# A change to a kernel

A Trainium2 kernel in Tile for eight cores. Each change is traced through the code before it is run; then its result is given, and at the end why.

## The reference

~~~python
import jax, jax.numpy as jnp
from jax import lax
import numpy as np
D_MODEL = 1024
BATCH = 1
SEQ = 1024
DEPTH = 1
SB_HEADS = 8
SB_HEAD_DIM = 64
SB_WIDTH = SB_HEADS * SB_HEAD_DIM
Q_BLOCK = 128
HG_HEADS = 4
HG_KEY_DIM = 128
HG_VAL_DIM = 128
HG_KEY_WIDTH = HG_HEADS * HG_KEY_DIM
HG_WIDTH = HG_HEADS * HG_VAL_DIM
HG_CHUNK = 64
MIX_WIDTH = SB_WIDTH + HG_WIDTH
FFN_HIDDEN = -(-8 * D_MODEL // (3 * 256)) * 256
IN_SIZES = (SB_WIDTH, SB_WIDTH, SB_WIDTH, HG_KEY_WIDTH, HG_KEY_WIDTH,
            HG_WIDTH, HG_WIDTH, D_MODEL, D_MODEL)
IN_WIDTH = sum(IN_SIZES)
EPS = 1e-6
kernel_name = "stickbreaking_hgrn2_gated_hybrid_block"
def rms_norm(x, g):
    xf = x.astype(jnp.float32)
    y = xf * lax.rsqrt(jnp.mean(xf * xf, axis=-1, keepdims=True) + EPS)
    return (y * g.astype(jnp.float32)).astype(x.dtype)
def split_cols(t, sizes):
    idx, acc = [], 0
    for s in sizes[:-1]:
        acc += s
        idx.append(acc)
    return jnp.split(t, idx, axis=-1)
def stick_breaking_attention(q, k, v):
    seq = q.shape[2]
    scale = SB_HEAD_DIM ** -0.5
    outs = []
    for blk in range(seq // Q_BLOCK):
        t0 = blk * Q_BLOCK
        end = t0 + Q_BLOCK
        qb, kb, vb = q[:, :, t0:end], k[:, :, :end], v[:, :, :end]
        z = jnp.einsum('bhtd,bhsd->bhts', qb, kb).astype(jnp.float32) * scale
        t_idx = t0 + jnp.arange(Q_BLOCK)[:, None]
        s_idx = jnp.arange(end)[None, :]
        causal = s_idx < t_idx
        sp = jnp.where(causal, jax.nn.softplus(z), 0.0)
        rest = lax.cumsum(sp, axis=3, reverse=True) - sp
        w = jnp.where(causal, jnp.exp(jax.nn.log_sigmoid(z) - rest), 0.0)
        outs.append(jnp.einsum('bhts,bhsd->bhtd', w.astype(vb.dtype), vb))
    return jnp.concatenate(outs, axis=2)
def hgrn2_mixer(q_in, f_in, i_in, g_in, lb, norm_g):
    B, S, _ = q_in.shape
    n_chunks = S // HG_CHUNK
    f = lb + (1.0 - lb) * jax.nn.sigmoid(f_in.astype(jnp.float32))
    log_f = jnp.log(f)
    key = 1.0 - f
    q = jax.nn.silu(q_in.astype(jnp.float32))
    val = i_in.astype(jnp.float32)
    def to_chunks(t):
        return t.reshape(B, n_chunks, HG_CHUNK, HG_HEADS, -1).transpose(1, 0, 3, 2, 4)
    mask = jnp.tril(jnp.ones((HG_CHUNK, HG_CHUNK), dtype=bool))[:, :, None]
    def step(state, xs):
        qc, kc, vc, gc = xs
        b = jnp.cumsum(gc, axis=2)
        diff = b[:, :, :, None, :] - b[:, :, None, :, :]
        decay = jnp.exp(jnp.where(mask, diff, -jnp.inf))
        attn = jnp.einsum('bhtk,bhsk,bhtsk->bhts', qc, kc, decay)
        o_intra = jnp.einsum('bhts,bhsv->bhtv', attn, vc)
        o_inter = jnp.einsum('bhtk,bhkv->bhtv', qc * jnp.exp(b), state)
        b_last = b[:, :, -1:, :]
        new_state = jnp.exp(b_last[:, :, 0, :])[..., None] * state + \
            jnp.einsum('bhsk,bhsv->bhkv', kc * jnp.exp(b_last - b), vc)
        return new_state, o_intra + o_inter
    s0 = jnp.zeros((B, HG_HEADS, HG_KEY_DIM, HG_VAL_DIM), jnp.float32)
    _, o = lax.scan(step, s0, (to_chunks(q), to_chunks(key), to_chunks(val), to_chunks(log_f)))
    o = o.transpose(1, 0, 3, 2, 4).reshape(B, S, HG_HEADS, HG_VAL_DIM)
    o = rms_norm(o, norm_g)
    gate = jax.nn.silu(g_in.astype(jnp.float32)).reshape(B, S, HG_HEADS, HG_VAL_DIM)
    return (o * gate).reshape(B, S, HG_WIDTH).astype(q_in.dtype)
def hybrid_layer(x, norm1_g, w_in, q_norm_g, k_norm_g, lb, hg_norm_g, w_branch, w_out,
                 norm2_g, w_gate, w_up, w_down):
    B, S, _ = x.shape
    xn = rms_norm(x, norm1_g)
    proj = xn @ w_in
    q_sb, k_sb, v_sb, q_hg, f_hg, i_hg, g_hg, gate_sb, gate_hg = split_cols(proj, IN_SIZES)
    def heads(t):
        return t.reshape(B, S, SB_HEADS, SB_HEAD_DIM).transpose(0, 2, 1, 3)
    q = rms_norm(heads(q_sb), q_norm_g)
    k = rms_norm(heads(k_sb), k_norm_g)
    o_sb = stick_breaking_attention(q, k, heads(v_sb))
    o_sb = o_sb.transpose(0, 2, 1, 3).reshape(B, S, SB_WIDTH)
    o_hg = hgrn2_mixer(q_hg, f_hg, i_hg, g_hg, lb, hg_norm_g)
    y_sb = o_sb @ w_branch[:SB_WIDTH]
    y_hg = o_hg @ w_branch[SB_WIDTH:]
    mixed = jax.nn.sigmoid(gate_sb) * y_sb + jax.nn.sigmoid(gate_hg) * y_hg
    h = x + mixed @ w_out
    hn = rms_norm(h, norm2_g)
    ffn = (jax.nn.silu(hn @ w_gate) * (hn @ w_up)) @ w_down
    return h + ffn
def setup_float32(seed: int = 0) -> dict:
    key = jax.random.key(0)
    ks = jax.random.split(key, 13)
    n = jax.random.normal
    f32 = jnp.float32
    return {
        "x": n(ks[0], (BATCH, SEQ, D_MODEL), f32),
        "norm1_g": 1.0 + 0.02 * n(ks[1], (DEPTH, D_MODEL), f32),
        "w_in": n(ks[2], (DEPTH, D_MODEL, IN_WIDTH), f32) * D_MODEL ** -0.5,
        "q_norm_g": 1.0 + 0.02 * n(ks[3], (DEPTH, SB_HEAD_DIM), f32),
        "k_norm_g": 1.0 + 0.02 * n(ks[4], (DEPTH, SB_HEAD_DIM), f32),
        "lb_table": 0.5 * n(ks[5], (DEPTH + 1, HG_KEY_WIDTH), f32),
        "hg_norm_g": 1.0 + 0.02 * n(ks[6], (DEPTH, HG_VAL_DIM), f32),
        "w_branch": n(ks[7], (DEPTH, MIX_WIDTH, D_MODEL), f32) * SB_WIDTH ** -0.5,
        "w_out": n(ks[8], (DEPTH, D_MODEL, D_MODEL), f32) * D_MODEL ** -0.5,
        "norm2_g": 1.0 + 0.02 * n(ks[9], (DEPTH, D_MODEL), f32),
        "w_ffn_gate": n(ks[10], (DEPTH, D_MODEL, FFN_HIDDEN), f32) * D_MODEL ** -0.5,
        "w_ffn_up": n(ks[11], (DEPTH, D_MODEL, FFN_HIDDEN), f32) * D_MODEL ** -0.5,
        "w_ffn_down": n(ks[12], (DEPTH, FFN_HIDDEN, D_MODEL), f32) * FFN_HIDDEN ** -0.5,
    }
def reference_float32(x, norm1_g, w_in, q_norm_g, k_norm_g, lb_table, hg_norm_g, w_branch, w_out,
              norm2_g, w_ffn_gate, w_ffn_up, w_ffn_down):
    lower_bounds = jnp.cumsum(jax.nn.softmax(lb_table.astype(jnp.float32), axis=0), axis=0)
    h = x
    for layer in range(DEPTH):
        h = hybrid_layer(h, norm1_g[layer], w_in[layer], q_norm_g[layer], k_norm_g[layer],
                         lower_bounds[layer], hg_norm_g[layer], w_branch[layer], w_out[layer],
                         norm2_g[layer], w_ffn_gate[layer], w_ffn_up[layer], w_ffn_down[layer])
    return h
_drawn_inputs = setup_float32
def setup_float32(seed=0):
    import zlib
    import numpy as np
    out = dict(_drawn_inputs(seed))
    spreads = {}
    factors = {'norm1_g': 3.997,
     'q_norm_g': 23.23,
     'k_norm_g': 32.13,
     'lb_table': 2.899,
     'hg_norm_g': 8.0,
     'norm2_g': 12.999}
    for name, (base, spread) in spreads.items():
        noise = np.random.default_rng([zlib.crc32(name.encode()), seed]).standard_normal(out[name].shape)
        drawn = base * np.exp(spread * noise) if base else spread * noise
        out[name] = __import__('jax').numpy.asarray(drawn.astype(out[name].dtype))
    for name, factor in factors.items():
        out[name] = (out[name] * factor).astype(out[name].dtype)
    return out
def setup_inputs():
    return {k: jnp.asarray(v).astype(jnp.bfloat16) for k, v in setup_float32(0).items()}
def reference(**inputs):
    out = reference_float32(**{k: v.astype(jnp.float32) for k, v in inputs.items()})
    return jax.tree.map(lambda v: v.astype(jnp.bfloat16), out)
~~~

## The kernel

This version passes the check below. Parts that the changes do not touch are left out, as marked.

~~~python
import numpy as np
from contextlib import ExitStack
import concourse.bass as bass
import concourse.tile as tile
from concourse import mybir
from concourse.libnrt import PhysicalAddress, logical_to_physical_core_id
from concourse.replica_groups import get_dma_mask_from_physical
F32 = mybir.dt.float32
F16 = mybir.dt.float16
BF = mybir.dt.bfloat16
U8 = mybir.dt.uint8
AF = mybir.ActivationFunctionType
OP = mybir.AluOpType
AX = mybir.AxisListType
G8 = [list(range(8))]
EPS = 1e-6
HID = 2816
def input_shard_spec():
    return {}
def _consts():
    i = np.arange(128)
    ident = np.eye(128, dtype=np.float16)
    lstrict = (i[:, None] > i[None, :]).astype(np.float16)
    ones = np.ones((128, 128), np.float16)
    f16 = np.stack([ident, lstrict, ones], axis=1)
    masks = []
    for lv in range(8):
        if lv == 0:
            m = i[:, None] == i[None, :]
        else:
            c = 1 << (lv - 1)
            same = (i[:, None] // (2 * c)) == (i[None, :] // (2 * c))
            m = same & ((i[:, None] // c) % 2 == 0) & ((i[None, :] // c) % 2 == 1)
        masks.append(m)
    u8 = np.stack(masks, axis=1).astype(np.uint8)
    return f16, u8
def kernel(tc, ins, outs):
    nc = tc.nc
    out = outs[0]
    V, S, P, T, D = nc.vector, nc.scalar, nc.gpsimd, nc.tensor, nc.sync
# ... lines 41 to 44 left out
    cu_d = nc.inline_tensor(cu8, name="c_u8")
    par = np.arange(8) % 2
    par_d = nc.inline_tensor(np.stack([1 - par, par], axis=1).astype(np.float32), name="c_par")
    vh4 = (V.partition_id() % 2) * 4
    vbase = (vh4, 4 - vh4)
# ... lines 50 to 56 left out
    dbase = (dh, 512 - dh)
    x_in = ins["x"][0]
    w_in = ins["w_in"][0].rearrange("(k p) n -> p k n", p=128)
    w_br = ins["w_branch"][0].rearrange("(k p) n -> p k n", p=128)
    w_o = ins["w_out"][0].rearrange("(k p) n -> p k n", p=128)
    w_g = ins["w_ffn_gate"][0].rearrange("(k p) n -> p k n", p=128)
    w_u = ins["w_ffn_up"][0].rearrange("(k p) n -> p k n", p=128)
    w_d = ins["w_ffn_down"][0].rearrange("(k p) n -> p k n", p=128)
    NPRE = 3
    with ExitStack() as top:
        pp = top.enter_context(tc.sbuf_pool(name="persist", bufs=1))
        ps = top.enter_context(tc.psum_pool(name="ps", bufs=1))
        def mm(shape=(128, 512), dt=F32):
            return ps.tile(list(shape), dt, name="mm", tag="mm", bufs=3)
        def hgp(shape=(128, 4, 128), dt=F32):
            return ps.tile(list(shape), dt, name="hgp", tag="hgp", bufs=2)
        def tp(shape, dt):
            return ps.tile(list(shape), dt, name="tp", tag="tp", bufs=1)
        def acc(shape):
            return ps.tile(list(shape), F32, name="acc", tag="acc", bufs=2)
        cf = pp.tile([128, 3, 128], F16, name="cf")
        cm = pp.tile([128, 8, 128], U8, name="cm")
        ident, lstrict, ones = cf[:, 0, :], cf[:, 1, :], cf[:, 2, :]
        identb = pp.tile([128, 128], BF, name="identb")
        nhalf = pp.tile([128, 16], F32, name="nhalf")
        V.memset(nhalf[:], -0.5)
        wz = pp.tile([128, 512], BF, name="wz")
        V.memset(wz[:], 0.0)
        wt = pp.tile([128, 16], F32, name="wt")
        S.activation(wt[:], nhalf[:], AF.Tanh)
        wp = acc([128, 512])
        T.matmul(wp[:, 0:128], lhsT=wz[:, 0:128], rhs=wz[:, bass.ds(tslot, 128)], start=True, stop=True)
        V.memset(wt[:, bass.ds(vh4, 1)], 0.0)
        for i in range(14):
            T.matmul(wp[:], lhsT=wz[:, 0:128], rhs=wz[:], start=True, stop=True)
        xown = pp.tile([128, 1024], BF, name="xown")
        wbr = pp.tile([128, 8, 1024], BF, name="wbr")
        wo = pp.tile([128, 8, 1024], BF, name="wo")
        osend = pp.tile([128, 8, 64], BF, name="osend")
        orecv = pp.tile([128, 8, 64], BF, name="orecv")
        xs = pp.tile([128, 8, 3, 128], F16, name="xs")
        xr = pp.tile([128, 8, 3, 128], F16, name="xr")
        Es = pp.tile([128, 128], BF, name="Es")
        Er = pp.tile([128, 8, 128], BF, name="Er")
        msk = pp.tile([128, 2], F32, name="msk")
        scr = pp.tile([1, 128], BF, name="scr")
        vecs = pp.tile([128, 24], BF, name="vecs")
        vecf = pp.tile([128, 32], F32, name="vecf")
        ngb = pp.tile([128, 128], BF, name="ngb")
        wgt = [pp.tile([128, 8, 512], BF, name=f"wgt{c}", tag=f"wgt{c}") for c in range(NPRE)]
        wup = [pp.tile([128, 8, 512], BF, name=f"wup{c}", tag=f"wup{c}") for c in range(NPRE)]
        def rms_pow(dst, ssq, n, width):
            V.tensor_scalar(dst, ssq, 1.0 / n, EPS, op0=OP.mult, op1=OP.add)
            return P.tensor_tensor(out=dst, in0=dst, in1=nhalf[:, 0:width], op=OP.pow)
        with tc.sbuf_pool(name="early", bufs=1) as pe, tc.sbuf_pool(name="ph1", bufs=1) as p1, tc.sbuf_pool(name="work", bufs=2) as wk, ExitStack() as ph1x:
            wtok = pe.tile([128, 8, 192], BF, name="wtok")
            wqf = pe.tile([128, 8, 256], BF, name="wqf")
            wig = pe.tile([128, 8, 256], BF, name="wig")
            wgs = pe.tile([128, 8, 256], BF, name="wgs")
            xr_ = [p1.tile([128, 8, 512], BF, name=f"xr{hf}", tag=f"xr{hf}") for hf in range(2)]
            S.dma_start(out=vecs[:, 0:8], in_=ins["norm1_g"][0].rearrange("(k p) -> p k", p=128))
            S.dma_start(out=wqf[:, :, 128:256], in_=w_in[:, :, bass.ds(2048 + (spid // 2) * 128, 128)])
            S.dma_start(out=cf[:], in_=cf_d[:])
            for r in range(2):
                P.dma_start(out=vecs[:, 19 + r:20 + r], in_=ins["lb_table"][r, bass.ds((ppid // 2) * 128, 128)].rearrange("(p o) -> p o", o=1))
            for hf in range(2):
                P.dma_start(out=vecs[64 * hf:64 * hf + 64, 16:17], in_=ins["q_norm_g"][0].rearrange("(p o) -> p o", o=1))
                P.dma_start(out=vecs[64 * hf:64 * hf + 64, 17:18], in_=ins["k_norm_g"][0].rearrange("(p o) -> p o", o=1))
            def ldx(sl):
                for kq in range(2):
                    D.dma_start(out=xr_[sl][:, 4 * kq:4 * kq + 4, :], in_=x_in[bass.ds(dbase[sl], 512), kq * 512:kq * 512 + 512], transpose=True)
            ldx(0)
            D.dma_start(out=wqf[:, :, 0:128], in_=w_in[:, :, bass.ds(1536 + h * 128, 128)])
            for j, base in enumerate((0, 512, 1024)):
                D.dma_start(out=wtok[:, :, j * 64:(j + 1) * 64], in_=w_in[:, :, bass.ds(base + pid * 64, 64)])
            ldx(1)
# ... lines 133 to 148 left out
            def after(later, earlier, why):
                tc.add_manual_dep(later.ins, earlier.ins.name, mybir.DependencyInfo(mybir.DependencyClass.Sync, mybir.DependencyReason.DATA), reason=why)
            def issue(pieces):
                for dst, src in pieces:
                    d = D.dma_start(out=dst, in_=src)
                    if len(done) >= 3:
                        after(d, done[-3], "pace")
                    done.append(d)
# ... lines 157 to 159 left out
            xT = pp.tile([128, 2, 8, 512], BF, name="xT", tag="xT")
            rstd = p1.tile([128, 8], F32, name="rstd")
            rb = pe.tile([128, 2, 512], F32, name="rb")
# ... lines 163 to 167 left out
            def xprep(hf):
                for k in range(8):
                    with (tc.issue_after(dgl[0].ins) if hf else ExitStack()):
                        V.tensor_scalar(xT[:, hf, k, :], xr_[hf][:, k, :], g1[:, k:k + 1], None, op0=OP.mult)
            def stats(hf):
                sq = pe.tile([128, 8, 512], BF, name="sq", tag="sq")
                for q in range(4):
                    xs_ = xr_[hf][:, 2 * q:2 * q + 2, :]
                    if q % 2 == 0 or (hf == 1 and q == 1):
                        S.activation(sq[:, 2 * q:2 * q + 2, :], xs_, AF.Square)
                    else:
                        with (tc.issue_after(dgl[0].ins) if hf else ExitStack()):
                            V.tensor_tensor(out=sq[:, 2 * q:2 * q + 2, :], in0=xs_, in1=xs_, op=OP.mult)
                pss = tp((128, 512), F32)
                for k in range(8):
                    if hf == 0:
                        for _ in range(5 if k == 4 else 1):
                            T.matmul(wp[:], lhsT=wz[:, 0:128], rhs=wz[:], start=True, stop=True)
                    for b in range(4):
                        cs = T.matmul(pss[:, b:b + 1], lhsT=sq[:, k, b * 128:(b + 1) * 128], rhs=ones[:, 0:1],
                                      start=b == 0 and k == 0, stop=b == 3 and k == 7)
                csl.append(cs)
                pw_.append(rms_pow(rstd[:, 4 * hf:4 * hf + 4], pss[:, 0:4], 1024, 4))
                dg = pe.tile([128, 4, 128], F16, name="dg", tag="dg")
                for b in range(4):
                    d = V.tensor_scalar(dg[:, b, :], ident, rstd[:, 4 * hf + b:4 * hf + b + 1], None, op0=OP.mult)
                dgl.append(d)
                prb = tp((128, 512), F32)
                pr = T.matmul(prb[:], lhsT=ones, rhs=dg[:].rearrange("p b f -> p (b f)"), start=True, stop=True)
                prl.append(pr)
                S.activation(rb[:, hf, :], prb[:], AF.Copy)
            omlb = vecf[:, 22:24]
            gqk = vecf[:, 21:22]
            def lbprep():
                V.tensor_copy(vecf[:, 19:21], vecs[:, 19:21])
                lt = vecf[:, 24:25]
                V.tensor_tensor(out=lt, in0=vecf[:, 20:21], in1=vecf[:, 19:20], op=OP.subtract)
                S.activation(lt, lt, AF.Tanh, scale=0.5)
                V.tensor_scalar(vecf[:, 22:23], lt, 0.25, 0.25, op0=OP.mult, op1=OP.add)
                V.tensor_scalar(vecf[:, 23:24], vecf[:, 22:23], -1.0, None, op0=OP.mult)
                V.tensor_scalar(vecf[:, 25:26], vecf[:, 22:23], -1.0, 1.0, op0=OP.mult, op1=OP.add)
            fT = p1.tile([128, 512], F32, name="fT")
            Kd = p1.tile([128, 512], F16, name="Kd")
            Qd = p1.tile([128, 512], F16, name="Qd")
            ig = p1.tile([128, 4, 256], F16, name="ig")
            last_th = []
            def fq():
# ... lines 215 to 224 left out
                fin = pe.tile([128, 512], F32, name="fin", tag="fin")
                qsg = pe.tile([128, 512], F32, name="qsg", tag="qsg")
                qraw = pe.tile([128, 512], F32, name="qraw", tag="qraw")
# ... lines 228 to 235 left out
            def igproj():
                for jj in range(2):
                    pt = acc((128, 2, 256))
                    for j in range(2):
                        for k in range(8):
                            T.matmul(pt[:, j, :], lhsT=xT[:, 0, k, (2 * jj + j) * 128:(2 * jj + j) * 128 + 128], rhs=wig[:, k, :],
                                     start=k == 0, stop=k == 7)
                    for j in range(2):
                        S.activation(ig[:, 2 * jj + j, :], pt[:, j, :], AF.Copy, scale=rstd[:, 2 * jj + j:2 * jj + j + 1])
            def gates(hf):
                for j in range(2):
                    pg = acc((128, 512))
                    for k in range(8):
                        T.matmul(pg[:], lhsT=wgs[:, k, j * 128:(j + 1) * 128], rhs=xT[:, hf, k, :], start=k == 0, stop=k == 7)
                    V.tensor_tensor(out=xs[:, bass.ds(vbase[hf], 4), j, :], in0=pg[:].rearrange("p (s f) -> p s f", s=4), in1=rb[:, hf, :].rearrange("p (s f) -> p s f", s=4), op=OP.mult)
            At = p1.tile([128, 4, 128], BF, name="At")
            Tt = [fT[:]]
            def levels(hooks):
                for lv in range(8):
# ... lines 255 to 263 left out
                    if lv > 0:
# ... lines 265 to 273 left out
                        nT = p1.tile([128, m], F32, name=f"T_{lv}")
# ... lines 275 to 279 left out
                    elif lv == 7:
                        S.activation(At[0:64, :, 64:128], pa[0:64, :, 64:128], AF.Copy)
                    elif lv == 6:
                        for i in range(2):
                            S.activation(At[64 * i:64 * i + 32, :, 64 * i + 32:64 * i + 64], pa[64 * i:64 * i + 32, :, 64 * i + 32:64 * i + 64], AF.Copy)
                    else:
                        V.copy_predicated(At[:], mb, pa[:])
            vq = p1.tile([128, 8, 192], F16, name="vq")
            qn = pe.tile([128, 8, 64], F16, name="qn")
            kn = pe.tile([128, 8, 64], F16, name="kn")
            qT = p1.tile([64, 1024], F16, name="qT")
            kT = p1.tile([64, 1024], F16, name="kT")
            rq = p1.tile([128, 8], F32, name="rq")
            rk = p1.tile([128, 8], F32, name="rk")
            def tokmm(hf):
                for b in range(4 * hf, 4 * hf + 4):
                    pt = hgp((128, 192)) if b == 3 else mm((128, 192))
                    for k in range(8):
                      with tc.issue_after(fql[0].ins):
                        T.matmul(pt[:], lhsT=xT[:, hf, k, (b % 4) * 128:(b % 4) * 128 + 128], rhs=wtok[:, k, :],
                                 start=k == 0, stop=k == 7)
                    S.activation(vq[:, bass.ds(sbase[hf] + b % 4, 1), :].rearrange("p o f -> p (o f)"), pt[:], AF.Copy, scale=rstd[:, b:b + 1])
            def toknorm(hf):
                bsl = slice(4 * hf, 4 * hf + 4)
                bs = slice(hf * 512, hf * 512 + 512)
                j2 = pe.tile([128, 4, 128], BF, name="j2", bufs=2)
                ss2 = pe.tile([128, 8], F32, name="ss2", bufs=2)
                t = tp([64, 2, 4, 128], F16)
                S.activation(j2[:], vq[:, bsl, 0:128], AF.Square)
                V.tensor_reduce(out=ss2[:].rearrange("p (a b) -> p b a", a=2), in_=j2[:].rearrange("p b (a f) -> p b a f", a=2), op=OP.add, axis=AX.X)
                rms_pow(rk[:, bsl], ss2[:, 4:8], 64, 4)
                rms_pow(rq[:, bsl], ss2[:, 0:4], 64, 4)
                V.tensor_tensor(out=kn[:, bsl, :], in0=vq[:, bsl, 64:128], in1=rk[:, bsl].unsqueeze(2).to_broadcast([128, 4, 64]), op=OP.mult)
                t = tp([64, 2, 4, 128], F16)
                for i in range(4):
                    T.transpose(t[:, 1, i, :], kn[:, 4 * hf + i, :], ident)
                S.activation(kT[:, bs], t[:, 1].rearrange("p a b -> p (a b)"), AF.Copy)
                V.tensor_tensor(out=qn[:, bsl, :], in0=vq[:, bsl, 0:64], in1=rq[:, bsl].unsqueeze(2).to_broadcast([128, 4, 64]), op=OP.mult)
                for i in range(4):
                    T.transpose(t[:, 0, i, :], qn[:, 4 * hf + i, :], ident)
                V.tensor_scalar(qT[:, bs], t[:, 0].rearrange("p a b -> p (a b)"), gqk[0:64], None, op0=OP.mult)
            sp, nl = {}, {}
            last_sp = [None]
            spa = [p1.tile([128, 4096], BF, name=f"spa{b}", tag=f"xr{b}") for b in range(2)] + [p1.tile([128, 1024], BF, name="spc")]
            spb = [spa[b // 4][:, b % 4 * 1024:b % 4 * 1024 + 1024] for b in range(9)]
            place = {}
            for (H, i), (b, o, n) in {(0, 0): (0, 0, 512), (0, 1): (1, 0, 384), (0, 3): (1, 768, 128), (0, 2): (2, 0, 256),
                                      (1, 6): (2, 512, 256), (1, 5): (3, 0, 384), (1, 7): (3, 768, 128), (1, 4): (4, 0, 512),
                                      (1, 3): (5, 0, 512), (1, 2): (6, 0, 512), (1, 1): (7, 0, 512), (1, 0): (8, 0, 512)}.items():
                place[H, i] = (spb[b][:, o:o + n], spb[b][:, o + n:o + 2 * n])
            def scores(H):
                for i in range(4 * H + 3, -1, -1):
                    t0 = max(512 * H, 128 * i)
                    n = 512 * H + 512 - t0
                    z = mm()
                    T.matmul(z[:, 0:n], lhsT=kT[:, i * 128:(i + 1) * 128], rhs=qT[:, t0:t0 + n],
                             start=True, stop=True)
                    sp[H, i], nl[H, i] = place[H, i]
                    with tc.issue_after(last_th[-1].ins):
                        S.activation(sp[H, i][:], z[:, 0:n], AF.Softplus)
                    last_sp[0] = S.activation(nl[H, i][:], z[:, 0:n], AF.Softplus, scale=-1.0)
                    if t0 == 128 * i:
                        P.affine_select(out=sp[H, i][:, 0:128], in_=sp[H, i][:, 0:128], pattern=[[1, 128]],
                                        compare_op=OP.is_gt, fill=0.0, base=0, channel_multiplier=-1)
                        P.affine_select(out=nl[H, i][:, 0:128], in_=nl[H, i][:, 0:128], pattern=[[1, 128]],
                                        compare_op=OP.is_gt, fill=30000.0, base=0, channel_multiplier=-1)
            stats(0)
            xprep(0)
            lbprep()
            fq()
            tokmm(0)
            V.tensor_copy(identb[:], ident)
            stats(1)
            xprep(1)
            with tc.issue_after(pw_[1].ins):
                P.memset(Er[:, 0, 0:1], 0.0)
                P.memset(xs[:, :, 2, :], 0.0)
# ... lines 357 to 359 left out
            xoT = pp.tile([128, 8, 128], BF, name="xoT")
            toT = tp((128, 8, 128), BF)
            for k in range(8):
                T.transpose(toT[:, k, :], xown[:, k * 128:(k + 1) * 128], identb[:])
            S.activation(xoT[:], toT[:], AF.Copy)
            gat = pe.tile([128, 4, 128], F32, name="gat", tag="qsg")
            def gatprep():
                last_th.append(S.activation(gat[:], ig[:, :, 128:256], AF.Tanh, scale=0.5))
                V.scalar_tensor_tensor(gat[:], gat[:], 1.0, ig[:, :, 128:256], op0=OP.add, op1=OP.mult)
                V.scalar_tensor_tensor(gat[:], gat[:], 0.25, ngb[:].unsqueeze(1).to_broadcast([128, 4, 128]), op0=OP.mult, op1=OP.mult)
# ... lines 370 to 372 left out
            scores(0)
            kt = tp([128, 4, 128], F16)
            for j in range(4):
                T.transpose(kt[:, j, :], Kd[:, j * 128:(j + 1) * 128], ident)
            ktS = wk.tile([128, 4, 128], F16, name="ktS", bufs=1)
            V.tensor_copy(ktS[:], kt[:])
            pS = hgp()
            for j in range(4):
                T.matmul(pS[:, j, :], lhsT=ktS[:, j, :], rhs=ig[:, j, 0:128], start=True, stop=True)
            ohg = hgp()
            St = [p1.tile([128, 128], F32, name=f"St{j}") for j in range(3)]
            Sb = None
            for j in range(4):
                T.matmul(ohg[:, j, :], lhsT=At[:, j, :], rhs=ig[:, j, 0:128], start=j == 0, stop=False)
                if Sb is not None:
                    T.matmul(ohg[:, j, :], lhsT=Qd[:, j * 128:(j + 1) * 128], rhs=Sb[:], start=False, stop=False)
                if j == 0:
                    V.tensor_copy(St[0][:], pS[:, 0, :])
                else:
                    V.scalar_tensor_tensor(St[j][:] if j < 3 else Es[:], St[j - 1][:], Tt[0][:, j:j + 1], pS[:, j, :], op0=OP.mult, op1=OP.add)
                if j < 3:
                    Sb = wk.tile([128, 128], BF, name="Sb")
                    P.tensor_copy(Sb[:], St[j][:])
            scores(1)
            cc = ph1x.enter_context(tc.collective(replica_groups=G8, shared_outs=[Er[:], xr[:], orecv[:]], sems=3))
            inc = cc.remote_dma_broadcast_einops(Er[:], Es[:], remote_sem=cc.sems[0], repeat="R p f -> S p R f")
            cc.wait_inc(cc.sems[0], inc, acquire=[Er[:]])
            osb = acc([128, 8, 64])
            first = [True]
            def weights(H, hook=None):
                A = None
                for i in range(4 * H + 3, -1, -1):
                    t0 = max(512 * H, 128 * i)
                    n = 512 * H + 512 - t0
                    pw = mm()
                    T.matmul(pw[:, 0:n], lhsT=ident, rhs=nl[H, i][:], start=True, stop=False)
                    T.matmul(pw[:, 0:n], lhsT=lstrict, rhs=sp[H, i][:], start=False, stop=A is None)
                    if A is not None:
                        an = A.shape[1]
                        T.matmul(pw[:, n - an:n], lhsT=ones, rhs=A[:], start=False, stop=True)
                    w = wk.tile([128, 512], F16, name="w")
                    with tc.issue_after(last_sp[0].ins):
                        S.activation(w[:, 0:n], pw[:, 0:n], AF.Exp, scale=-1.0)
                    if i > 0:
                        if A is None:
                            A = sp[H, i]
                        else:
                            nA = wk.tile([128, n], BF, name=f"A{n}")
                            an = A.shape[1]
                            V.tensor_tensor(out=nA[:, n - an:n], in0=A[:], in1=sp[H, i][:, n - an:n], op=OP.add)
                            if an < n:
                                V.tensor_copy(nA[:, 0:n - an], sp[H, i][:, 0:n - an])
                            A = nA
                    if i == 0 and H == 1:
                        hook()
                    for j in range(n // 128):
                        tb = t0 // 128 + j
                        T.matmul(osb[:, tb, :], lhsT=w[:, j * 128:(j + 1) * 128], rhs=vq[:, i, 128:192],
                                 start=first[0], stop=(H == 1 and i == 0 and j == n // 128 - 1))
                        first[0] = False
            gates(0)
            gates(1)
            Tc = p1.tile([128, 4], F32, name="Tc")
            P.tensor_copy(Tc[:, 0:1], msk[:, 1:2])
            for j in range(1, 4):
                P.tensor_tensor(out=Tc[:, j:j + 1], in0=Tc[:, j - 1:j], in1=Tt[0][:, j - 1:j], op=OP.mult)
            QE = p1.tile([128, 512], F16, name="QE")
            for j in range(4):
                V.tensor_scalar(QE[:, j * 128:(j + 1) * 128], Qd[:, j * 128:(j + 1) * 128], Tc[:, j:j + 1], None, op0=OP.mult)
            for j in range(4):
                emm = T.matmul(ohg[:, j, :], lhsT=QE[:, j * 128:(j + 1) * 128], rhs=Er[:, bass.ds(tslot, 1), :].rearrange("p o f -> p (o f)"), start=False, stop=j == 3)
            wx = pp.tile([128, 2, 8, 512], BF, name="wx", tag="xT")
            wgt.append(wx[:, 0])
            wup.append(wx[:, 1])
            extra = []
            for a, src in enumerate((w_g, w_u)):
                extra += [(wx[:, a, 4 * i:4 * i + 4, :], src[:, 4 * i:4 * i + 4, 512 * NPRE:512 * NPRE + 512]) for i in range(2)]
            with tc.issue_after(emm.ins):
                weights(0)
            osq = pe.tile([128, 4, 128], F32, name="osq", tag="fin")
            ssh = p1.tile([128, 4], F32, name="ssh")
            rsh = p1.tile([128, 4], F32, name="rsh")
            hsq = S.activation(osq[:], ohg[:], AF.Square)
            V.tensor_reduce(out=ssh[:], in_=osq[:], op=OP.add, axis=AX.X)
            rms_pow(rsh[:], ssh[:], 512, 4)
            V.tensor_tensor(out=gat[:], in0=gat[:], in1=ohg[:], op=OP.mult)
            hx = V.tensor_tensor(out=xs[:, bass.ds(vh4, 4), 2, :], in0=gat[:], in1=rsh[:].unsqueeze(2).to_broadcast([128, 4, 128]), op=OP.mult)
            inc = cc.remote_dma_broadcast_einops(xr[:].rearrange("p r j f -> p r (j f)"), xs[:].rearrange("p r j f -> p r (j f)"),
                                                 remote_sem=cc.sems[1], rearrange="R p S f -> S p R f")
            cc.wait_inc(cc.sems[1], inc, acquire=[xr[:]])
            ohs = pp.tile([128, 4, 128], F16, name="ohs")
            ohT = pp.tile([128, 4, 128], F16, name="ohT")
            ohc = []
            def hgrows():
                xh = xr[:, :, 2, :].rearrange("p (h r) f -> p h r f", r=2)
                V.tensor_tensor(out=ohs[:], in0=xh[:, :, 0, :], in1=xh[:, :, 1, :], op=OP.add)
                t2 = tp([128, 4, 128], F16)
                for j in range(4):
                    T.transpose(t2[:, j, :], ohs[:, j, :], ident)
                ohc.append(V.tensor_copy(ohT[:], t2[:]))
            with tc.issue_after(emm.ins), tc.issue_after(hsq.ins):
                weights(1, hgrows)
            oc = ohc[0]
            with tc.issue_after(oc.ins):
                V.tensor_copy(osend[:], osb[:])
            for j in (1, 0):
                th = S.activation(xr[:, :, j, :], xr[:, :, j, :], AF.Tanh, scale=0.5)
            with tc.issue_after(th.ins):
                S.activation(wt[:], nhalf[:], AF.Silu)
            inc = cc.remote_dma_broadcast_einops(orecv[:], osend[:], remote_sem=cc.sems[2], rearrange="R p S f -> S p R f")
            cc.wait_inc(cc.sems[2], inc, acquire=[orecv[:]])
            sent = cc.last_trigger
        with tc.sbuf_pool(name="ph2w", bufs=1, reuse_waits="tile") as p2w, tc.sbuf_pool(name="ph2", bufs=1, reuse_waits="tile") as p2:
            wgt += [p2w.tile([128, 8, min(512, HID - 512 * c)], BF, name=f"wgt{c}") for c in range(NPRE + 1, 6)]
            wup += [p2w.tile([128, 8, min(512, HID - 512 * c)], BF, name=f"wup{c}") for c in range(NPRE + 1, 6)]
# ... lines 488 to 490 left out
            for c in range(NPRE + 1, 6):
                n = wup[c].shape[2]
                with tc.issue_after(tick.ins):
                    D.dma_start(out=wgt[c][:], in_=w_g[:, :, 512 * c:512 * c + n])
                    D.dma_start(out=wup[c][:], in_=w_u[:, :, 512 * c:512 * c + n])
            wdn = [None] * 6
            def ldd(c):
                n = min(4, 22 - 4 * c)
                if c < 2:
                    wdn[c] = p2.tile([128, n, 1024], BF, name=f"wdn{c}")
                else:
                    t = ("wgt%d", "wup%d")[c % 2] % (c // 2 - 1)
                    wdn[c] = pp.tile([128, n, 1024], BF, name=t + "d", tag=t)
                with tc.issue_after(tick.ins):
                    D.dma_start(out=wdn[c][:], in_=w_d[:, 4 * c:4 * c + n, :])
            mixT = [p2.tile([128, 4, 128], F16, name=f"mixT{g}") for g in range(2)]
            m1 = [p2.tile([128, 4, 128], F16, name=f"m1_{g}") for g in range(2)]
            m2 = [p2.tile([128, 4, 128], F16, name=f"m2_{g}") for g in range(2)]
            def pbmm(g):
                pb = hgp()
                for j in range(4):
                    for k in range(4):
                        cs = slice((4 * g + j) * 128, (4 * g + j + 1) * 128)
                        pbm.append(T.matmul(pb[:, j, :], lhsT=wbr[:, 4 + k, cs], rhs=ohT[:, k, :], start=k == 0, stop=k == 3))
                V.scalar_tensor_tensor(m2[g][:], xr[:, 4 * g:4 * g + 4, 1, :], 1.0, pb[:], op0=OP.add, op1=OP.mult)
            pbm = []
            pbmm(0)
            t1 = tp([128, 4, 128], BF)
            for j in range(4):
                with tc.issue_after(pbm[-1].ins):
                    T.transpose(t1[:, j, :], orecv[:, 2 * j:2 * j + 2, :], identb[:])
            osT = p2.tile([128, 4, 128], BF, name="osT")
            V.tensor_copy(osT[:], t1[:])
            pbmm(1)
            for g in range(2):
                pa = mm((128, 4, 128))
                for j in range(4):
                    for k in range(4):
                        cs = slice((4 * g + j) * 128, (4 * g + j + 1) * 128)
                        T.matmul(pa[:, j, :], lhsT=wbr[:, k, cs], rhs=osT[:, k, :], start=k == 0, stop=k == 3)
                V.scalar_tensor_tensor(m1[g][:], xr[:, 4 * g:4 * g + 4, 0, :], 1.0, pa[:], op0=OP.add, op1=OP.mult)
                V.tensor_tensor(out=mixT[g][:], in0=m1[g][:], in1=m2[g][:], op=OP.add)
            ph = [acc([128, 4, 128]) for q in range(2)]
            hT = [p2.tile([128, 4, 128], F32, name=f"hT{q}") for q in range(2)]
            hgT = [p2.tile([128, 4, 128], BF, name=f"hgT{q}") for q in range(2)]
            phS = [p2.tile([128, 4, 128], F16, name=f"phS{q}") for q in range(2)]
            sqT = [p2.tile([128, 4, 128], F16, name=f"sqT{q}") for q in range(2)]
            for g in range(2):
                for q in range(2):
                    for j in range(4):
                        for k in range(4):
                            cs = slice((4 * q + j) * 128, (4 * q + j + 1) * 128)
                            T.matmul(ph[q][:, j, :], lhsT=wo[:, 4 * g + k, cs], rhs=mixT[g][:, k, :],
                                     start=g == 0 and j == 0 and k == 0, stop=g == 1 and j == 3 and k == 3)
            rh = p2.tile([128, 1], F32, name="rh")
            sh = tp([128, 512], F32)
            for q in range(2):
                V.scalar_tensor_tensor(hT[q][:], ph[q][:], 0.5, xoT[:, 4 * q:4 * q + 4, :], op0=OP.mult, op1=OP.add)
                V.tensor_tensor(out=hgT[q][:], in0=hT[q][:], in1=g2[:, 4 * q:4 * q + 4].unsqueeze(2).to_broadcast([128, 4, 128]), op=OP.mult)
                S.activation(sqT[q][:], hT[q][:], AF.Square, scale=1.0 / 32)
                S.activation(phS[q][:], ph[q][:], AF.Copy, scale=0.5)
            for k in range(8):
                T.matmul(sh[:, 0:1], lhsT=sqT[k // 4][:, k % 4, :], rhs=ones[:, 0:1], start=k == 0, stop=k == 7)
            V.tensor_scalar(rh[:], sh[:, 0:1], EPS, None, op0=OP.add)
            P.tensor_tensor(out=rh[:], in0=rh[:], in1=nhalf[:, 0:1], op=OP.pow)
            dgh = p2.tile([128, 128], F16, name="dgh")
            P.tensor_scalar(dgh[:], ident, rh[:], None, op0=OP.mult)
            T.matmul(sh[:, 128:256], lhsT=ones, rhs=dgh[:], start=True, stop=True)
            rb2 = p2.tile([128, 128], F32, name="rb2")
            V.tensor_copy(rb2[:], sh[:, 128:256])
            hres = p2.tile([128, 1024], F32, name="hres")
            aT = p2.tile([128, 22, 128], BF, name="aT")
            for c in range(6):
                nb = wup[c].shape[2] // 128
                pg = mm((128, 4, 128))
                pu = hgp()
                for j in range(nb):
                    for k in range(8):
                        T.matmul(pg[:, j, :], lhsT=wgt[c][:, k, j * 128:(j + 1) * 128], rhs=hgT[k // 4][:, k % 4, :], start=k == 0, stop=k == 7)
                for j in range(nb):
                    for k in range(8):
                        T.matmul(pu[:, j, :], lhsT=wup[c][:, k, j * 128:(j + 1) * 128], rhs=hgT[k // 4][:, k % 4, :], start=k == 0, stop=k == 7)
                sg = p2.tile([128, 4, 128], F32, name="sg", tag="sg", bufs=2)
                V.tensor_tensor(out=sg[:, 0:nb, :], in0=pg[:, 0:nb, :], in1=rb2[:].unsqueeze(1).to_broadcast([128, nb, 128]), op=OP.mult)
                S.activation(sg[:, 0:nb, :], sg[:, 0:nb, :], AF.Silu)
                V.tensor_tensor(out=aT[:, 4 * c:4 * c + nb, :], in0=sg[:, 0:nb, :], in1=pu[:, 0:nb, :], op=OP.mult)
                if c < 3:
                    ldd(2 * c)
                    ldd(2 * c + 1)
                if c < 2:
                    t3 = mm([128, 4, 128], F16)
                    for k in range(4):
                        T.transpose(t3[:, k, :], phS[c][:, k, :], ident)
                    V.tensor_tensor(out=hres[:, c * 512:c * 512 + 512], in0=t3[:].rearrange("p a b -> p (a b)"),
                                    in1=xown[:, c * 512:c * 512 + 512], op=OP.add)
            n0 = 0
            widths = (256, 256, 256, 256)
            every = [pp.tile([128, 8, w], BF, name=f"every{i}", tag=("wgt2", "wup2")[i]) for i, w in enumerate(widths[:2])]
            every += [p2.tile([128, 8, w], BF, name=f"every{i + 2}") for i, w in enumerate(widths[2:])]
            with tc.collective(replica_groups=G8, shared_outs=[e[:] for e in every], sems=4) as cc:
                osums = []
                for i, w in enumerate(widths):
# ... lines 593 to 597 left out
                    osum = p2.tile([128, w], BF, name=f"osum{i}")
                    V.scalar_tensor_tensor(osum[:], po[:], rh[:], hres[:, ns], op0=OP.mult, op1=OP.add)
                    osums.append(osum)
                for arm in tc.SwitchCoreId([mybir.EngineType.Pool, mybir.EngineType.SP], n=256):
                    rank = arm.logical % 8
                    phys = [logical_to_physical_core_id(arm.logical - rank + r, arm.node_id_4) for r in range(8)]
                    if rank == 0:
# ... lines 605 to 609 left out
                        for i, w in enumerate(widths):
                            D.dma_start(out=out[0, 0:128, n0:n0 + w], in_=osums[i][:])
                            D.dma_start(out=out[0, 128:1024, n0:n0 + w].rearrange("(r p) f -> p r f", r=7), in_=every[i][:, 1:8, :])
                            n0 += w
                    else:
                        to = PhysicalAddress.from_phys(phys[0], node_id=arm.node_id_4)
                        for i in range(4):
# ... lines 617 to 619 left out
~~~

## The check

Each version is built for the chip and then run in the instruction-level simulator with its race detector on. The run must end, and the outputs must be finite and agree with the reference within bounds. A version can fail by a data race, a semaphore race, a deadlock, NaN or inf, wrong values, a read of memory that it has not written, or a refusal by the build. The simulator fills memory that was never written with NaN and refuses most reads of bytes that still belong to an earlier tile. Tile gives a tile its slot at its first write; tiles of one tag take their slots in the order in which the code first writes them, while other ready work may be reordered; a deadlock over slots is found when the kernel is built.

## Change 1, to the kernel above

~~~diff
--- before.py
+++ after.py
@@ -20,9 +20,10 @@
 def _consts():
     i = np.arange(128)
     ident = np.eye(128, dtype=np.float16)
-    lstrict = (i[:, None] > i[None, :]).astype(np.float16)
+    linc = (i[:, None] >= i[None, :]).astype(np.float16)
+    future = np.where(i[:, None] >= i[None, :], 30000.0, 0.0).astype(np.float16)
     ones = np.ones((128, 128), np.float16)
-    f16 = np.stack([ident, lstrict, ones], axis=1)
+    f16 = np.stack([ident, linc, ones, future], axis=1)
     masks = []
     for lv in range(8):
         if lv == 0:
@@ -74,9 +75,9 @@
             return ps.tile(list(shape), dt, name="tp", tag="tp", bufs=1)
         def acc(shape):
             return ps.tile(list(shape), F32, name="acc", tag="acc", bufs=2)
-        cf = pp.tile([128, 3, 128], F16, name="cf")
+        cf = pp.tile([128, 4, 128], F16, name="cf")
         cm = pp.tile([128, 8, 128], U8, name="cm")
-        ident, lstrict, ones = cf[:, 0, :], cf[:, 1, :], cf[:, 2, :]
+        ident, linc, ones, future = (cf[:, i, :] for i in range(4))
         identb = pp.tile([128, 128], BF, name="identb")
         nhalf = pp.tile([128, 16], F32, name="nhalf")
         V.memset(nhalf[:], -0.5)
@@ -313,20 +314,23 @@
                 t = tp([64, 2, 4, 128], F16)
                 for i in range(4):
                     T.transpose(t[:, 1, i, :], kn[:, 4 * hf + i, :], ident)
-                S.activation(kT[:, bs], t[:, 1].rearrange("p a b -> p (a b)"), AF.Copy)
+                S.activation(kT[:, bs], t[:, 1].rearrange("p a b -> p (a b)"), AF.Copy, scale=-1.0)
                 V.tensor_tensor(out=qn[:, bsl, :], in0=vq[:, bsl, 0:64], in1=rq[:, bsl].unsqueeze(2).to_broadcast([128, 4, 64]), op=OP.mult)
                 for i in range(4):
                     T.transpose(t[:, 0, i, :], qn[:, 4 * hf + i, :], ident)
                 V.tensor_scalar(qT[:, bs], t[:, 0].rearrange("p a b -> p (a b)"), gqk[0:64], None, op0=OP.mult)
-            sp, nl = {}, {}
+            sp = {}
             last_sp = [None]
-            spa = [p1.tile([128, 4096], BF, name=f"spa{b}", tag=f"xr{b}") for b in range(2)] + [p1.tile([128, 1024], BF, name="spc")]
-            spb = [spa[b // 4][:, b % 4 * 1024:b % 4 * 1024 + 1024] for b in range(9)]
+            spa = [p1.tile([128, 4096], F16, name=f"spa{b}", tag=f"xr{b}") for b in range(2)]
             place = {}
-            for (H, i), (b, o, n) in {(0, 0): (0, 0, 512), (0, 1): (1, 0, 384), (0, 3): (1, 768, 128), (0, 2): (2, 0, 256),
-                                      (1, 6): (2, 512, 256), (1, 5): (3, 0, 384), (1, 7): (3, 768, 128), (1, 4): (4, 0, 512),
-                                      (1, 3): (5, 0, 512), (1, 2): (6, 0, 512), (1, 1): (7, 0, 512), (1, 0): (8, 0, 512)}.items():
-                place[H, i] = (spb[b][:, o:o + n], spb[b][:, o + n:o + 2 * n])
+            used = 0
+            for H in range(2):
+                for i in range(4 * H + 3, -1, -1):
+                    n = 512 * H + 512 - max(512 * H, 128 * i)
+                    if used % 4096 + n > 4096:
+                        used = 4096
+                    place[H, i] = spa[used // 4096][:, used % 4096:used % 4096 + n]
+                    used += n
             def scores(H):
                 for i in range(4 * H + 3, -1, -1):
                     t0 = max(512 * H, 128 * i)
@@ -334,15 +338,12 @@
                     z = mm()
                     T.matmul(z[:, 0:n], lhsT=kT[:, i * 128:(i + 1) * 128], rhs=qT[:, t0:t0 + n],
                              start=True, stop=True)
-                    sp[H, i], nl[H, i] = place[H, i]
+                    sp[H, i] = place[H, i]
                     with tc.issue_after(last_th[-1].ins):
-                        S.activation(sp[H, i][:], z[:, 0:n], AF.Softplus)
-                    last_sp[0] = S.activation(nl[H, i][:], z[:, 0:n], AF.Softplus, scale=-1.0)
+                        last_sp[0] = S.activation(sp[H, i][:], z[:, 0:n], AF.Softplus, scale=-1.0)
                     if t0 == 128 * i:
                         P.affine_select(out=sp[H, i][:, 0:128], in_=sp[H, i][:, 0:128], pattern=[[1, 128]],
                                         compare_op=OP.is_gt, fill=0.0, base=0, channel_multiplier=-1)
-                        P.affine_select(out=nl[H, i][:, 0:128], in_=nl[H, i][:, 0:128], pattern=[[1, 128]],
-                                        compare_op=OP.is_gt, fill=30000.0, base=0, channel_multiplier=-1)
             stats(0)
             xprep(0)
             lbprep()
@@ -405,8 +406,10 @@
                     t0 = max(512 * H, 128 * i)
                     n = 512 * H + 512 - t0
                     pw = mm()
-                    T.matmul(pw[:, 0:n], lhsT=ident, rhs=nl[H, i][:], start=True, stop=False)
-                    T.matmul(pw[:, 0:n], lhsT=lstrict, rhs=sp[H, i][:], start=False, stop=A is None)
+                    T.matmul(pw[:, 0:n], lhsT=kT[:, i * 128:(i + 1) * 128], rhs=qT[:, t0:t0 + n], start=True, stop=False)
+                    if t0 == 128 * i:
+                        T.matmul(pw[:, 0:128], lhsT=ident, rhs=future, start=False, stop=False)
+                    T.matmul(pw[:, 0:n], lhsT=linc, rhs=sp[H, i][:], start=False, stop=A is None)
                     if A is not None:
                         an = A.shape[1]
                         T.matmul(pw[:, n - an:n], lhsT=ones, rhs=A[:], start=False, stop=True)
@@ -417,7 +420,7 @@
                         if A is None:
                             A = sp[H, i]
                         else:
-                            nA = wk.tile([128, n], BF, name=f"A{n}")
+                            nA = wk.tile([128, n], F16, name=f"A{n}")
                             an = A.shape[1]
                             V.tensor_tensor(out=nA[:, n - an:n], in0=A[:], in1=sp[H, i][:, n - an:n], op=OP.add)
                             if an < n:
@@ -427,8 +430,9 @@
                         hook()
                     for j in range(n // 128):
                         tb = t0 // 128 + j
-                        T.matmul(osb[:, tb, :], lhsT=w[:, j * 128:(j + 1) * 128], rhs=vq[:, i, 128:192],
-                                 start=first[0], stop=(H == 1 and i == 0 and j == n // 128 - 1))
+                        with (tc.issue_after(t2l[-1].ins) if H == 1 and i == 0 else ExitStack()):
+                            T.matmul(osb[:, tb, :], lhsT=w[:, j * 128:(j + 1) * 128], rhs=vq[:, i, 128:192],
+                                     start=first[0], stop=(H == 1 and i == 0 and j == n // 128 - 1))
                         first[0] = False
             gates(0)
             gates(1)
@@ -463,12 +467,13 @@
             ohs = pp.tile([128, 4, 128], F16, name="ohs")
             ohT = pp.tile([128, 4, 128], F16, name="ohT")
             ohc = []
+            t2l = []
             def hgrows():
                 xh = xr[:, :, 2, :].rearrange("p (h r) f -> p h r f", r=2)
                 V.tensor_tensor(out=ohs[:], in0=xh[:, :, 0, :], in1=xh[:, :, 1, :], op=OP.add)
                 t2 = tp([128, 4, 128], F16)
                 for j in range(4):
-                    T.transpose(t2[:, j, :], ohs[:, j, :], ident)
+                    t2l.append(T.transpose(t2[:, j, :], ohs[:, j, :], ident))
                 ohc.append(V.tensor_copy(ohT[:], t2[:]))
             with tc.issue_after(emm.ins), tc.issue_after(hsq.ins):
                 weights(1, hgrows)
@@ -555,9 +560,7 @@
             P.tensor_tensor(out=rh[:], in0=rh[:], in1=nhalf[:, 0:1], op=OP.pow)
             dgh = p2.tile([128, 128], F16, name="dgh")
             P.tensor_scalar(dgh[:], ident, rh[:], None, op0=OP.mult)
-            T.matmul(sh[:, 128:256], lhsT=ones, rhs=dgh[:], start=True, stop=True)
             rb2 = p2.tile([128, 128], F32, name="rb2")
-            V.tensor_copy(rb2[:], sh[:, 128:256])
             hres = p2.tile([128, 1024], F32, name="hres")
             aT = p2.tile([128, 22, 128], BF, name="aT")
             for c in range(6):
@@ -569,7 +572,11 @@
                         T.matmul(pg[:, j, :], lhsT=wgt[c][:, k, j * 128:(j + 1) * 128], rhs=hgT[k // 4][:, k % 4, :], start=k == 0, stop=k == 7)
                 for j in range(nb):
                     for k in range(8):
-                        T.matmul(pu[:, j, :], lhsT=wup[c][:, k, j * 128:(j + 1) * 128], rhs=hgT[k // 4][:, k % 4, :], start=k == 0, stop=k == 7)
+                        pum = T.matmul(pu[:, j, :], lhsT=wup[c][:, k, j * 128:(j + 1) * 128], rhs=hgT[k // 4][:, k % 4, :], start=k == 0, stop=k == 7)
+                    if c == 0 and j == 2:
+                        with tc.issue_after(pum.ins):
+                            T.matmul(sh[:, 128:256], lhsT=ones, rhs=dgh[:], start=True, stop=True)
+                        V.tensor_copy(rb2[:], sh[:, 128:256])
                 sg = p2.tile([128, 4, 128], F32, name="sg", tag="sg", bufs=2)
                 V.tensor_tensor(out=sg[:, 0:nb, :], in0=pg[:, 0:nb, :], in1=rb2[:].unsqueeze(1).to_broadcast([128, nb, 128]), op=OP.mult)
                 S.activation(sg[:, 0:nb, :], sg[:, 0:nb, :], AF.Silu)
~~~

### Trace

1. The hunks in order.
 - `_consts`: `lstrict` becomes the inclusive `linc`, and `future` is added. `cf` grows from 3 to 4 planes (768 to 1024 bytes per partition).
 - `toknorm`: `kT` is evicted with `scale=-1.0`.
 - `nl` and `spc` go. `sp` becomes F16, packed into two tiles of tags `xr0` and `xr1`.
 - `scores`: one Softplus per block and one `affine_select`.
 - `weights`: `pw` is built from `kT`/`qT`, `future`, `linc` and `A`. `nA` becomes F16. The last `osb` matmuls get `issue_after(t2l[-1].ins)`.
 - `hgrows`: fills `t2l`.
 - FFN: the `sh[:, 128:256]` matmul and the `rb2` copy move into c = 0, j = 2.

2. Constants. `ident, linc, ones, future = (cf[:, i, :] for i in range(4))` matches the stack order. `S.dma_start(out=cf[:], in_=cf_d[:])` fills all four planes, provided the inline tensor takes the stacked array; its line is among those left out. 30000 is a multiple of 16, so F16 holds it exactly. All four planes arrive by one DMA, which `ident` readers already depend on.

3. Sign algebra. With `kT` = -k, `z` in PSUM is -z. `AF.Softplus, scale=-1.0` gives softplus(z), the old `sp`. `pw` is -z plus the sum of `sp` over s' >= s (`linc[s', s]` is 1 for s' >= s) plus `ones` times the later blocks. The reference exponent is log_sigmoid(z) - rest = z - softplus(z) - rest, which is -pw. The printed readers of `kT` are `scores` and `weights` only, and both expect the new sign.

4. Mask. `ident.T @ future` puts `future[s, t]` = 30000 where s >= t; the reference keeps s < t. `affine_select` keeps t - s > 0, so masked `sp` is 0. Is 30000 large enough against -z? With gains 23.23 and 32.13, unit-rms 64-vectors and 1/8, |z| cannot go much beyond 6000 apart from gain spread. Masked `pw` stays above 20000 and Exp gives 0.

5. PSUM accumulation of `pw`. The first matmul covers `[:, 0:n]` with `start=True`, M = 128, so the bank's bits are cleared on all four quadrants and set on the n columns. `future` adds on columns 0:128 with `start=False`; `linc` adds on n; `ones` adds on the last `an`. For i = 7, H = 1: n = 128, A is None, and `linc` carries stop. For i = 4: n = 512, an = 384, columns 128:512. For i = 0, H = 1: t0 = 512, not 128*i, so no mask. K = 64 operands start at partition 0, as in `scores`. The Trainium skill's PSUM page gives accumulation where the bit is set, which is each later matmul's case.

6. Packing. H = 0: n = 128, 256, 384, 512, offsets 0, 128, 384, 768, `used` 1280. H = 1: i = 7 at 1280, 6 at 1408, 5 at 1664, 4 at 2048, 3 at 2560, 2 at 3072, 1 at 3584 (3584 + 512 = 4096, not above), then `used` = 4096 and i = 0 lands in `spa[1]` at 0. No overlap. Each tile is 8192 bytes, equal to `xr_`'s 8*512*2.

7. Slot waits. `spa[0]` takes `xr0` at the first Softplus of `scores(0)`; its old readers are `stats(0)` and `xprep(0)`. `spa[1]` takes `xr1` at (1, 0); its old readers are `stats(1)` and `xprep(1)`. All are written earlier and none needs `sp`. No cycle.

8. Longer reads of `kT` and `qT`. Both sit untagged in `p1`, open through `weights(1)`, and nothing rewrites them. `toknorm(0)` and `toknorm(1)` fill 0:512 and 512:1024; the calls lie in omitted lines, but `scores(0)` and `scores(1)` together already read all of them.

9. `t2l`. The list is assigned after `weights(0)` runs, yet the conditional evaluates it only for H == 1 and i == 0, when `hook()` has just appended four transposes. Can the edge close a loop? The transposes need `ohs`, which needs `xr` from collective 1, fed by `xs` and `gat`; none needs the last `osb` columns. `osend` comes after. The wait ends.

10. Moved `sh` matmul. It reads `dgh`, made from `rh`, made from `sh[:, 0:1]`; `start=True` clears bits after that column has been consumed. The neighbours on the tensor engine write `pu`, a `hgp` bank, while `sh` is a `tp` bank. `rb2` is copied before the first `sg`. The pool chain to `dgh` needs no FFN matmul, so no cycle. No printed later `tp` tile competes.

11. Numeric range. Softplus up to some thousands fits F16; `A` sums at most seven such values, below 65504. `w` stays near 1. No overflow.

12. Precision. Does `-z + sp` cancel badly? Formerly `nl` = softplus(-z) was stored directly, near 0 for large z. Now z is fp32 while `sp` is rounded to F16. z has a spread near 8*23.23*32.13/8 = 746; F16 spacing is 0.5 in 512..1024 and 1 in 1024..2048. A winning weight of 1 becomes exp of an error up to 0.25 or 0.5. Over the spread the rms is about 0.15.

13. Reach of that error. `o_sb` has size about 4 (v from norm gain 4), while `o_hg` is about 8 times silu of a spread-4 gate, near 22. So 15% of the smaller branch is about 3% of `mixed`, and several per cent at most after the FFN. The earlier bfloat16 `xT` already moves z by about one unit, flipping rare winners, so the bounds must admit some error of this kind. The bounds are not printed; this remains the open risk.

14. Weighing. Ordering, slots, masks and PSUM groups close. The riskiest new access is the K = 64 `kT`/`qT` matmul opening `pw`, closed by its `start=True` over all n columns. The only fault with substance is the F16 cancellation of step 12, diluted in step 13. The forecast is a pass, with wrong values as the main alternative.

Verdict before the run: it passes the check (chance of passing: 62 in 100).

### Result

The version gave wrong values.

~~~text
AssertionError: relative error 4.163948e-02 > 2e-2
assert 0.04163948421679222 < 0.02
~~~

## Trying a fix

Step 12 found it: the F16 rounding of `sp` against fp32 -z gives the relative error of 0.0416 over 2e-2. The repair must drop that difference; since sigmoid(z) = 1 - exp(-sp), each weight is exp(-strict sum) - exp(-inclusive sum), with one Softplus kept.

~~~diff
--- before.py
+++ after.py
@@ -22,7 +22,7 @@
     ident = np.eye(128, dtype=np.float16)
     linc = (i[:, None] >= i[None, :]).astype(np.float16)
-    future = np.where(i[:, None] >= i[None, :], 30000.0, 0.0).astype(np.float16)
+    lstrict = (i[:, None] > i[None, :]).astype(np.float16)
     ones = np.ones((128, 128), np.float16)
-    f16 = np.stack([ident, linc, ones, future], axis=1)
+    f16 = np.stack([ident, linc, ones, lstrict], axis=1)
     masks = []
     for lv in range(8):
@@ -78,5 +78,5 @@
         cf = pp.tile([128, 4, 128], F16, name="cf")
         cm = pp.tile([128, 8, 128], U8, name="cm")
-        ident, linc, ones, future = (cf[:, i, :] for i in range(4))
+        ident, linc, ones, lstrict = (cf[:, i, :] for i in range(4))
         identb = pp.tile([128, 128], BF, name="identb")
         nhalf = pp.tile([128, 16], F32, name="nhalf")
@@ -406,15 +406,15 @@
                     t0 = max(512 * H, 128 * i)
                     n = 512 * H + 512 - t0
-                    pw = mm()
-                    T.matmul(pw[:, 0:n], lhsT=kT[:, i * 128:(i + 1) * 128], rhs=qT[:, t0:t0 + n], start=True, stop=False)
-                    if t0 == 128 * i:
-                        T.matmul(pw[:, 0:128], lhsT=ident, rhs=future, start=False, stop=False)
-                    T.matmul(pw[:, 0:n], lhsT=linc, rhs=sp[H, i][:], start=False, stop=A is None)
-                    if A is not None:
-                        an = A.shape[1]
-                        T.matmul(pw[:, n - an:n], lhsT=ones, rhs=A[:], start=False, stop=True)
                     w = wk.tile([128, 512], F16, name="w")
-                    with tc.issue_after(last_sp[0].ins):
-                        S.activation(w[:, 0:n], pw[:, 0:n], AF.Exp, scale=-1.0)
+                    wi = wk.tile([128, 512], F16, name="wi", bufs=1)
+                    for dst, tri in ((w, lstrict), (wi, linc)):
+                        pw = mm()
+                        T.matmul(pw[:, 0:n], lhsT=tri, rhs=sp[H, i][:], start=True, stop=A is None)
+                        if A is not None:
+                            an = A.shape[1]
+                            T.matmul(pw[:, n - an:n], lhsT=ones, rhs=A[:], start=False, stop=True)
+                        with tc.issue_after(last_sp[0].ins):
+                            S.activation(dst[:, 0:n], pw[:, 0:n], AF.Exp, scale=-1.0)
+                    V.tensor_tensor(out=w[:, 0:n], in0=w[:, 0:n], in1=wi[:, 0:n], op=OP.subtract)
                     if i > 0:
                         if A is None:
~~~

Large z now appears only in sums whose exponential is zero, so its F16 rounding is harmless. Where the mask sets `sp` to 0 both exponentials are equal and the weight is exactly 0, so `future` is not needed. `wi` adds 1024 bytes, less than the 2048 that `spc` gave back. The second `mm` tile is freed by its own Exp, so no slot cycle arises. Main risk: F16 rounding of the two exponentials near 1, or a second error source. Chance of passing: 85 in 100.

The patched version passed the check.

The pass bears out that the rounding difference in the exponent was the fault and shows that the errors left stay within the bound. The patch also removes `future` and the opening `kT`/`qT` matmul, so the run alone does not separate these from the rounding; the algebra and the mask of steps 3 and 4 do. The patched version was not run on a chip. The patch cures it in the arithmetic, not by ordering; the one explicit edge it adds is that the second Exp, like the first, is queued behind `last_sp`. It gives up `future` and the `kT`/`qT` matmul that opened `pw`, adds a second Exp and a subtraction per block, and lets the single-buffered `wi` hold back the next block's Exp. No other printed place needs mending.

## Why change 1 failed

The rule is arithmetic and comes from the code: a small difference of two large numbers loses its value when either of them is rounded with a spacing that is not small beside that difference. Before the change `nl` was computed directly as softplus(-z), so an almost-zero value kept its relative precision in BF, and `lstrict` kept an element's own softplus(z) out of its exponent. A chip would be harmed too, since the F16 tile and the subtraction are in the code.

The trace in hindsight. Step 12 found the cause with the right size, about 0.15 rms. Step 13 then set it aside: "The earlier bfloat16 `xT` already moves z by about one unit, flipping rare winners, so the bounds must admit some error of this kind." It was not checked whether the two errors act alike. In the passing kernel a winner with large z uses softplus(-z), which is flat there, so a unit of error in z leaves its weight at 1. In the changed kernel the rounding reaches the exponent of every such winner. The passing form therefore showed nothing about the bounds admitting this.

Step 13 also reached several per cent after the FFN, which is no small figure for a bound to absorb. Step 14 called it "diluted", which holds as far as `mixed`, but the product `sg` times `pu` can then raise the relative error. Step 11's "`w` stays near 1" overlooks the same rounding, though its finding of no overflow holds. The packing and the PSUM groups, steps 5 and 6, hold. The patched version keeps the packing and the F16 `sp`, and passes: the storage format did harm only through the subtraction.

To carry over. When a directly computed log-sigmoid is replaced by z minus a stored softplus(z), take half the storage format's spacing at the real size of z as the largest absolute error in the exponent. Carry it to the output, and do not excuse it by an input error that the old saturating form suppressed.
